# A change to a kernel

A Trainium2 kernel in Tile. Each change is traced through the code before it is run; then its result is given, and at the end why.

## The inputs

From the reference program:

~~~python
D_MODEL = 2048
BATCH = 1
SEQ = 512
DEPTH = 1
HEAD_DIM = 128
N_Q_HEADS = 8
N_KV_HEADS = 2
Q_GROUP = N_Q_HEADS // N_KV_HEADS
ATTN_W = N_Q_HEADS * HEAD_DIM
KV_W = N_KV_HEADS * HEAD_DIM
Q_BLOCK = 128
ROPE_AXIS_DIM = HEAD_DIM // 2
ROPE_THETA = 10000.0
GRID_W = 64
CONV_W = D_MODEL // 2
CONV_K = 3
OFF_Q = 0
OFF_K = OFF_Q + ATTN_W
OFF_V = OFF_K + KV_W
OFF_CH = OFF_V + KV_W
OFF_CB = OFF_CH + CONV_W
OFF_CC = OFF_CB + CONV_W
OFF_GA = OFF_CC + CONV_W
OFF_GC = OFF_GA + D_MODEL
W_IN = OFF_GC + D_MODEL
PEER_HEADS = 8
PEER_N_KEYS = 128
PEER_N_EXPERTS = PEER_N_KEYS * PEER_N_KEYS
PEER_DK = 256
PEER_HALF = PEER_DK // 2
PEER_TOPK = 16
PEER_CHUNK = 128
PLE_DIM = 256
EPS = 1e-6
kernel_name = 'hybrid_gqa_shortconv_peer_encoder_block'
_drawn_inputs = setup_inputs
def setup_inputs(seed: int = 0) -> dict:
    key = jax.random.key(seed)
    ks = jax.random.split(key, 20)
    f32 = jnp.float32
    nrm = lambda k, shape, s: jax.random.normal(k, shape, f32) * s
    gain = lambda k, shape: 1.0 + 0.05 * jax.random.normal(k, shape, f32)
    return {
        'x': nrm(ks[0], (BATCH, SEQ, D_MODEL), 1.0),
        'p': nrm(ks[1], (DEPTH, BATCH, SEQ, PLE_DIM), 1.0),
        'g_mix': gain(ks[2], (DEPTH, D_MODEL)),
        'w_in': nrm(ks[3], (DEPTH, D_MODEL, W_IN), D_MODEL ** -0.5),
        'g_q': gain(ks[4], (DEPTH, HEAD_DIM)),
        'g_k': gain(ks[5], (DEPTH, HEAD_DIM)),
        'conv_w': nrm(ks[6], (DEPTH, CONV_K, CONV_W), CONV_K ** -0.5),
        'w_attn_out': nrm(ks[7], (DEPTH, ATTN_W, D_MODEL), ATTN_W ** -0.5),
        'w_conv_out': nrm(ks[8], (DEPTH, CONV_W, D_MODEL), CONV_W ** -0.5),
        'w_out': nrm(ks[9], (DEPTH, D_MODEL, D_MODEL), D_MODEL ** -0.5),
        'g_ffn': gain(ks[10], (DEPTH, D_MODEL)),
        'w_peer_q': nrm(ks[11], (DEPTH, D_MODEL, PEER_HEADS * PEER_DK), D_MODEL ** -0.5),
        'peer_sub_keys': nrm(ks[12], (DEPTH, PEER_HEADS, 2, PEER_N_KEYS, PEER_HALF), PEER_HALF ** -0.5),
        'peer_u': nrm(ks[13], (DEPTH, PEER_N_EXPERTS, D_MODEL), D_MODEL ** -0.5),
        'peer_v': nrm(ks[14], (DEPTH, PEER_N_EXPERTS, D_MODEL), PEER_HEADS ** -0.5),
        'g_ple': gain(ks[15], (DEPTH, D_MODEL)),
        'w_ple': nrm(ks[16], (DEPTH, PLE_DIM, D_MODEL), PLE_DIM ** -0.5),
        'w_ple_gate': nrm(ks[17], (DEPTH, D_MODEL, D_MODEL), D_MODEL ** -0.5),
    }
def setup_inputs(seed=0):
    import zlib
    import numpy as np
    out = dict(_drawn_inputs(seed))
    spreads = {}
    factors = {'g_q': 8.0, 'g_k': 7.56, 'g_ple': 6.606}
    for name, (base, spread) in spreads.items():
        noise = np.random.default_rng([zlib.crc32(name.encode()), seed]).standard_normal(out[name].shape)
        drawn = base * np.exp(spread * noise) if base else spread * noise
        out[name] = __import__('jax').numpy.asarray(drawn.astype(out[name].dtype))
    for name, factor in factors.items():
        out[name] = (out[name] * factor).astype(out[name].dtype)
    return out
~~~

## The kernel

This version passes the check below. Parts that the changes do not touch are left out, as marked.

~~~python
from contextlib import ExitStack
import numpy as np
import concourse.bass as bass
import concourse.tile as tile
from concourse import mybir
from concourse._compat import with_exitstack
F32 = mybir.dt.float32
F32R = mybir.dt.float32r
BF16 = mybir.dt.bfloat16
I32 = mybir.dt.int32
U32 = mybir.dt.uint32
AF = mybir.ActivationFunctionType
ALU = mybir.AluOpType
AX = mybir.AxisListType
P = 128
D = 2048
S = 512
NB = S // P
KC = D // P
# ... lines 20 to 27 left out
OFF_GA = OFF_CC + CONV_W
OFF_GC = OFF_GA + D
W_IN = OFF_GC + D
PH = 8
TOPK = 16
PLE = 256
EPS = 1e-6
GRID_W = 64
NE = 16384
# ... lines 37 to 52 stand in the diff
@with_exitstack
def block_kernel(ctx: ExitStack, tc: tile.TileContext, a, out):
    nc = tc.nc
    ctx.enter_context(tc.manual_schedule())
    def pool(name, bufs=1, **kw):
        return tc.tile_pool(name=name, bufs=bufs, **kw)
    cp = ctx.enter_context(pool("const"))
    wp = ctx.enter_context(pool("wts", side="right"))
    dp = ctx.enter_context(pool("dram", space=bass.MemoryType.DRAM))
    pp = ctx.enter_context(pool("psum", space=bass.MemoryType.PSUM))
    turn = [0]
    def bank(name, tag=None):
        if tag is None:
            tag = ("tp", "a", "o", "G")[turn[0] % 4]
            turn[0] += 1
        return pp.tile([P, 512], F32, name=name, tag=tag, bufs=2)
    class Stream:
        def __init__(self):
            self.items, self.loaded, self.parts, self.halves = [], 0, [], []
            self.used, self.share, self.turn = 0, 0, 0
        def add(self, w, k0, kn, n0, nn, raw=False, tile_of=None):
            self.items.append((w, k0, kn, n0, nn, raw, tile_of))
        def load(self, n=4):
            while self.loaded < min(len(self.items), self.used + n):
                w, k0, kn, n0, nn, raw, tile_of = self.items[self.loaded]
                t = tile_of() if tile_of else wp.tile([P, kn * nn], F32, name="wraw", tag="wraw", bufs=4)
                t = t.rearrange("p (k n) -> p k n", k=kn)
                nc.sync.dma_start(
                    t, w[k0 * P:(k0 + kn) * P, n0:n0 + nn].rearrange("(k p) n -> p k n", p=P))
                kp = kn if raw else 512 // nn
                first = len(self.parts)
                for k in range(0, kn, kp):
                    self.parts.append((t[:, k:k + kp, :], raw))
                self.halves.append((first, kp, kn))
                self.loaded += 1
        def split(self, upto):
            for i in range(getattr(self, "done", 0), min(upto + 1, len(self.parts))):
                t, raw = self.parts[i]
                if not raw:
                    sh = [P, t.shape[1], t.shape[2]]
                    h = wp.tile(sh, F32R, name="wh", tag="wh", bufs=4)
                    l = wp.tile(sh, F32R, name="wl", tag="wl", bufs=4)
                    nc.scalar.activation(h, t, AF.Copy)
                    self.turn = self.turn % 8 + self.share
                    (nc.gpsimd if self.turn >= 8 else nc.vector).tensor_sub(l, t, h.bitcast(F32))
                    self.parts[i] = ((h, l), raw)
                self.done = i + 1
        def next(self):
            self.load()
            first, kp, kn = self.halves[self.used]
            self.used += 1
            self.load()
            stream = self
            class Piece:
                def __getitem__(self, j):
                    i = first + j // kp
                    stream.split(i + AHEAD)
                    t, raw = stream.parts[i]
                    if raw:
                        return t[:, j % kp, :]
                    return t[0][:, j % kp, :], t[1][:, j % kp, :]
            return Piece()
    ws = Stream()
    wi = a["w_in"]
    def cols_f(w, kt, n0, raw=False):
        for k0 in range(0, kt, 4):
            ws.add(w, k0, 4, n0, 256, raw)
    def cols_t(w, kt, n0):
        for k0 in range(0, kt, 2):
            ws.add(w, k0, 2, n0, 512)
    for first in (True, False):
        for n in range(3 if first else 2):
            cols_t(wi, KC, n * 512)
        for p_ in range(4):
            for off in (OFF_CH, OFF_CC, OFF_CB):
                cols_f(wi, KC, off + 256 * p_, first)
        for p_ in range(8):
            cols_f(wi, KC, OFF_GA + 256 * p_)
            cols_f(wi, KC, OFF_GC + 256 * p_)
            cols_f(a["w_attn_out"], 8, 256 * p_)
            cols_f(a["w_conv_out"], 8, 256 * p_)
        for n in range(4):
            cols_t(a["w_out"], KC, n * 512)
        for h in range(PH):
            cols_f(a["w_peer_q"], KC, 256 * h, first)
    def mm3(ps, ah, al, bh, bl, first, last):
        nc.tensor.matmul(ps, ah, bh, start=first, stop=False)
        nc.tensor.matmul(ps, ah, bl, start=False, stop=False)
        nc.tensor.matmul(ps, al, bh, start=False, stop=last)
    ident = cp.tile([P, P], F32, name="ident")
    nc.gpsimd.memset(ident, 0.0)
    nc.gpsimd.affine_select(out=ident, in_=ident, compare_op=ALU.not_equal, fill=1.0, base=0,
                            pattern=[[-1, P]], channel_multiplier=1)
    def bcast(src, n):
        return bass.AP(tensor=src.tensor, offset=src.offset, ap=[[0, P], [1, n]])
    def rstd_of(ss, n, scale, dst, tmp_pool, nm):
        v = tmp_pool.tile([P, n], F32, name=nm + "v", tag="nt_v")
        r = tmp_pool.tile([P, n], F32, name=nm + "r", tag="nt_r")
        q = tmp_pool.tile([P, n], F32, name=nm + "q", tag="nt_q")
        nc.vector.tensor_scalar(v, ss, scale, EPS, op0=ALU.mult, op1=ALU.add)
        nc.scalar.activation(r, v, AF.Sqrt)
        nc.vector.reciprocal(r, r)
        nc.vector.tensor_mul(q, r, r)
        nc.vector.tensor_mul(q, q, v)
# ... lines 157 to 169 stand in the diff
                ahead.append(get(q4 + 2))
            pv = ps.rearrange("p (j t) -> p j t", t=P)
            hs = hT[:, q4 * 4:q4 * 4 + 4, b * P:(b + 1) * P]
            nc.scalar.activation(hs, pv, AF.Copy)
            late.append((lT[:, q4 * 4:q4 * 4 + 4, b * P:(b + 1) * P], pv, hs))
            if q4:
                l, p0_, h0_ = late.pop(0)
                nc.vector.tensor_sub(l, p0_, h0_.bitcast(F32))
        l, p0_, h0_ = late.pop(0)
        nc.vector.tensor_sub(l, p0_, h0_.bitcast(F32))
    xv = a["x"][0].rearrange("(b p) d -> b p d", p=P)
    TB = 2 * P
    TR = S - P
    u_t, v_t = a["peer_u"][0], a["peer_v"][0]
    x1d = dp.tile([2, P, D], F32, name="x1d")
    gd = dp.tile([16, P, P, 16], F32, name="gd")
    h2A, idxA, gateA, dots = {}, {}, {}, {}
    def block_tiles(p_, b):
        h2A[b] = p_.tile([P, D], F32, name=f"h2_{b}")
        idxA[b] = p_.tile([P, P], I32, name=f"idx{b}")
        gateA[b] = p_.tile([P, P], F32, name=f"gateA{b}")
        dots[b] = p_.tile([P, P], F32, name=f"dots{b}")
    def rows(nm="rows"):
        return rp.tile([P, D], F32, name=nm, tag="rows", bufs=NROWS)
    def tmp(shape, dt=F32, nm="t1"):
        return lt.tile([P] + shape, dt, name=nm, tag="t1", bufs=4)
    def tA_pair():
        return [lta.tile([P, KC, P], F32R, name="tA" + s, tag="tA" + s) for s in "HL"]
    class Bg:
        def __init__(self):
            self.gens, self.ahead, self.out, self.credit, self.pairs = [], [], 0, 0.0, False
        def add(self, g):
            self.gens.append(g)
# ... lines 203 to 232 left out
        def drain(self):
            while self.step():
                pass
    bg = Bg()
# ... lines 237 to 239 left out
    def u_steps(b):
        for k in range(P):
            t = []
            def issue(k=k, t=t):
                t.append(rows())
                gather(t[0], u_t, idxA[b][:, k:k + 1])
            def consume(k=k, t=t):
                nc.vector.scalar_tensor_tensor(t[0], t[0], 1.0, h2A[b], op0=ALU.mult, op1=ALU.mult,
                                               accum_out=dots[b][:, k:k + 1])
            yield 1, 2.95, issue, consume
    def v_steps(b):
        def start():
            nc.sync.dma_start(h2A[b], x1d[b])
            nc.scalar.activation(dots[b], dots[b], AF.Gelu)
            nc.vector.tensor_mul(dots[b], dots[b], gateA[b])
        late = []
        def add_late():
            while late:
                nc.vector.tensor_add(h2A[b], h2A[b], late.pop(0))
        k = 0
        while k < P:
            n = 2 if bg.pairs and k and k + 1 < P else 1
            t = []
            def issue(k=k, t=t, n=n):
                for i in range(n):
                    t.append(rows())
                    gather(t[i], v_t, idxA[b][:, k + i:k + i + 1])
            def consume(k=k, t=t, n=n):
                if k == 0:
                    start()
                h = [dots[b][:, k + i:k + i + 1] for i in range(n)]
                if n == 1:
                    add_late()
                    nc.vector.scalar_tensor_tensor(h2A[b], t[0], h[0], h2A[b], op0=ALU.mult, op1=ALU.add)
                else:
                    for i in range(2):
                        nc.scalar.activation(t[i], t[i], AF.Copy, scale=h[i])
                    nc.gpsimd.tensor_add(t[0], t[0], t[1])
                    add_late()
                    late.append(t[0])
            yield n, 2.95 * n, issue, consume
            k += n
    def w_out(srcs, xts, us):
        nb = len(xts)
        ssn = sm.tile([P, nb, 4], F32, name="ssn", tag="ssn")
        for n in range(4):
            pss = [bank("wo") for _ in range(nb)]
            ns = slice(n * 512, (n + 1) * 512)
# ... lines 288 to 295 left out
            for i in range(nb):
                nc.vector.tensor_add(xts[i][:, ns], pss[i], xts[i][:, ns])
                sq = tmp([512], BF16, "sq1")
# ... lines 299 to 301 left out
        nc.vector.reduce_sum(ssr, ssn, axis=AX.X)
# ... lines 303 to 307 left out
    io16 = cp.tile([P, TOPK], BF16, name="io16")
    nc.gpsimd.iota(io16, pattern=[[1, TOPK]], base=0, channel_multiplier=0,
# ... lines 310 to 313 left out
    def load_keys(kt):
        kt = kt.rearrange("p (q t) -> p q t", t=P)
        for q in range(8):
            kraw = tmp([2, P], nm="kraw")
            nc.sync.dma_start(kraw, a["peer_sub_keys"][0, q].rearrange("s n c -> n s c"))
            ps = bank("kt")
            for j in range(2):
                nc.tensor.transpose(ps[:, j * P:(j + 1) * P], kraw[:, j, :], ident)
            nc.scalar.activation(kt[:, q * 2:q * 2 + 2, :], ps[:, :256].rearrange("p (j t) -> p j t", t=P), AF.Copy)
        return kt
# ... lines 324 to 326 left out
        for vals, sc2, v16, i16 in chains:
            nc.vector.max_index(out=i16[:, 0:8], in_max=v16[:, 0:8], in_values=vals)
        for vals, sc2, v16, i16 in chains:
            nc.vector.match_replace(out=sc2, in_to_replace=v16[:, 0:8], in_values=vals, imm_value=-3.0e38)
        for vals, sc2, v16, i16 in chains:
            nc.vector.max(out=v16[:, 8:16], in_=sc2)
        for vals, sc2, v16, i16 in chains:
            nc.vector.max_index(out=i16[:, 8:16], in_max=v16[:, 8:16], in_values=sc2)
# ... lines 335 to 343 stand in the diff
                return lt.tile([P, nb] + shape, dt, name=n, tag=n, bufs=bufs)
            sv = t_([2, TOPK], F32, "sv")
            si = t_([2, TOPK], U32, "si")
            z = t_([2, P], F32, "z")
            rows_ = [[(hp[:, b, s, :], z[:, b, s, :], sv[:, b, s, :], si[:, b, s, :]) for b in range(nb)]
                     for s in range(2)]
            for r in (rows_ if nb > 1 else [rows_[0] + rows_[1]]):
                top16(r)
                yield
            sif = t_([2, TOPK], BF16, "sif")
            cand = t_([100], F32, "cand")
            z2 = t_([100], F32, "z2")
            tp = t_([3, TOPK], U32, "tp")
            for lo, hi, a0, a1, w in ((0, 48, 0, 3, 16), (48, 100, 3, 16, 4)):
                sh = [P, nb, a1 - a0, w]
                nc.vector.tensor_tensor(cand[:, :, lo:hi].rearrange("p n (a b) -> p n a b", b=w),
                                        sv[:, :, 0, a0:a1, None].to_broadcast(sh),
                                        sv[:, :, 1, None, 0:w].to_broadcast(sh), op=ALU.add)
            nc.vector.tensor_copy(sif, si)
            top16([(cand[:, b], z2[:, b], tv[:, b, h, :], tp[:, b, 0, :]) for b in range(nb)])
            yield
            nc.vector.tensor_single_scalar(tp[:, :, 1], tp[:, :, 0], 4, op=ALU.logical_shift_right)
            nc.vector.tensor_single_scalar(tp[:, :, 2], tp[:, :, 0], 2, op=ALU.logical_shift_right)
            pf = t_([3, TOPK], F32, "pf")
            nc.vector.tensor_copy(pf, tp)
            ab = t_([2, TOPK], BF16, "ab")
            nc.vector.scalar_tensor_tensor(ab[:, :, 0], pf[:, :, 2], -9.0, pf[:, :, 1], op0=ALU.add, op1=ALU.max)
            nc.vector.tensor_scalar(pf[:, :, 1], ab[:, :, 0], 12.0, 36.0, op0=ALU.mult, op1=ALU.min)
            nc.vector.scalar_tensor_tensor(pf[:, :, 2], ab[:, :, 0], 4.0, pf[:, :, 1], op0=ALU.mult, op1=ALU.add)
            nc.vector.tensor_sub(ab[:, :, 1], pf[:, :, 0], pf[:, :, 2])
            for s in range(2):
                eq = t_([TOPK, TOPK], BF16, "eq", 2)
                for b in range(nb):
                    nc.vector.tensor_tensor(eq[:, b], ab[:, b, s, :, None].to_broadcast([P, TOPK, TOPK]),
                                            io16[:, None, :].to_broadcast([P, TOPK, TOPK]), op=ALU.is_equal)
                nc.vector.tensor_tensor(eq, eq, sif[:, :, s, None, :].to_broadcast([P, nb, TOPK, TOPK]),
                                        op=ALU.mult)
                nc.vector.reduce_sum(self.ij[s][:, :, h * TOPK:(h + 1) * TOPK], eq, axis=AX.X)
                if s == 0:
                    yield
        def finish(self):
            nb = self.nb
            tvv = self.tv.rearrange("p b h k -> p (b h) k")
            gv = self.gate.rearrange("p b (h k) -> p (b h) k", k=TOPK)
            nc.vector.tensor_tensor(gv, tvv, tvv[:, :, 0:1].to_broadcast([P, nb * PH, TOPK]), op=ALU.subtract)
            gf = self.gate.rearrange("p b n -> p (b n)")
            nc.scalar.activation(gf, gf, AF.Exp)
            gs = lt.tile([P, nb * PH], F32, name="gs", tag="gs")
# ... lines 392 to 401 stand in the diff
                nc.scalar.activation(qB[:, s, :], psB[s][:, :TB], AF.Copy)
        yield
        pt = bank("qt", "tp")
        for s in range(2):
            nc.tensor.transpose(pt[:, s * P:(s + 1) * P], qA[:, s * P:(s + 1) * P], ident)
        qt = tmp([256], nm="qt")
        nc.scalar.activation(qt, pt[:, :256], AF.Copy)
        if psB:
            pk = bank("ks", "tp")
            for b in range(2):
                for s in range(2):
# ... lines 413 to 419 stand in the diff
            nc.tensor.matmul(pk[:, s * P:(s + 1) * P], qt[:, s * P:(s + 1) * P], keysT[:, 2 * h + s, :],
                             start=True, stop=True)
# ... lines 422 to 428 stand in the diff
                if next(g, 0) == 0:
                    run.remove(g)
        for h in range(PH):
            psA = bank("qA", "a")
            psB = [bank("qB", t) for t in ("o", "G")] if tB else None
            for k4 in range(4):
                w = ws.next()
                for j in range(4):
                    k = k4 * 4 + j
                    f, e = k == 0, k == KC - 1
                    if tB is None:
                        nc.tensor.matmul(psA[:, :256], tA[:, k, :], w[j], start=f, stop=e)
                    else:
                        mm3(psA[:, :256], tA[0][:, k, :], tA[1][:, k, :], *w[j], f, e)
                    if tB:
                        for s in range(2):
                            ns = slice(s * P, (s + 1) * P)
# ... lines 446 to 457 stand in the diff
        nc.vector.tensor_copy(gateA[b], sel.gate[:, 0, :])
        nc.vector.scalar_tensor_tensor(sel.ij[0][:, 0, :], sel.ij[0][:, 0, :], 128.0, sel.ij[1][:, 0, :],
                                       op0=ALU.mult, op1=ALU.add)
        nc.vector.tensor_copy(idxA[b], sel.ij[0][:, 0, :])
    emp = ctx.enter_context(pool("early", side="right"))
    block_tiles(emp, 0)
    rp = ctx.enter_context(pool("rows", side="right"))
    acts = ExitStack()
    actp = acts.enter_context(pool("act"))
    hR = [actp.tile([P, KC, TR], F32R, name="hR" + s) for s in "HL"]
# ... lines 468 to 473 left out
    h0 = [fp.tile([P, KC, P], F32R, name="h0" + s) for s in "HL"]
    conv0 = [fp.tile([P, 8, P], F32R, name="conv0" + s) for s in "HL"]
    attn0 = [fp.tile([P, 8, P], F32R, name="attn0" + s) for s in "HL"]
    kT = ap_.tile([P, NKV, S], F32, name="kT")
    vsb = ap_.tile([P, NB, KV_W], F32, name="vsb")
    cosT = ap_.tile([P, NB, HD], F32, name="cosT")
    sinT = ap_.tile([P, NB, HD], F32, name="sinT")
# ... lines 481 to 484 left out
    def tokens_by_512(blocks, us=0):
        pss = [bank("qkv") for _ in blocks]
        for kt in range(8):
# ... lines 488 to 495 left out
    with pool("p0", side="right") as p0:
# ... lines 497 to 510 left out
        def norm_x(b):
            sq = p0.tile([P, D], BF16, name="sq0")
            ss = sm.tile([P, 1], F32, name="ss0", bufs=2)
            rs = sm.tile([P, 1], F32, name="rs0", bufs=2)
# ... lines 515 to 526 left out
        ps = bank("cw")
# ... lines 528 to 531 left out
    for c in range(0, KC, 4):
        cs_ = slice(c, c + 4)
        nc.gpsimd.tensor_add(h0f[:, cs_, :P], h0[0][:, cs_, :].bitcast(F32), h0[1][:, cs_, :].bitcast(F32))
    nc.gpsimd.tensor_add(h0f[:, :, P:], hR[0][:, :, :HW_ - P].bitcast(F32), hR[1][:, :, :HW_ - P].bitcast(F32))
    def norm_rope(qp, x, nb, nh, b0, gi):
        n = nb * nh
        ss = sm.tile([P, n], F32, name="ssq", tag="ssq")
        rs = sm.tile([P, n], F32, name="rsq", tag="rsq")
# ... lines 540 to 561 left out
        ps = bank("qkt")
# ... lines 563 to 567 left out
    def att_steps(qT, nq):
        with pool("soft", side="right") as sp:
            PT, prev, avq = {}, [], []
            def finish(h, b, pr):
                ps = bank("ptt")
                for j in range(4):
                    nc.tensor.transpose(ps[:, j * P:(j + 1) * P], pr[:, j * P:(j + 1) * P], ident)
                if b == 0:
                    PT[h] = sp.tile([P, 4, nq * P], F32, name="PT", bufs=2)
                nc.scalar.activation(PT[h][:, :, b * P:(b + 1) * P],
                                     ps.rearrange("p (j t) -> p j t", t=P), AF.Copy)
                if b == nq - 1:
                    avq.append(h)
# ... lines 581 to 587 left out
            for h in range(NQ):
                for b in range(nq):
# ... lines 590 to 593 left out
                    pr = sp.tile([P, S], F32, name="pr", bufs=3)
# ... lines 595 to 611 left out
    def conv_pair(tiles, x, nt, kt, nm, us):
        pss = [bank(nm)[:, :nt] for _ in range(2)]
        for k4 in range(kt // 4):
            w = ws.next()
            for n in range(2):
                ns = slice(n * P, (n + 1) * P)
# ... lines 618 to 664 left out
        live = True
        for i, _ in enumerate(main):
# ... lines 667 to 701 left out
    ws.share = 4
    lts = ExitStack()
    lt = lta = lts.enter_context(pool("late0", side="right"))
    mA = tA_pair()
    prev = []
    def merged_T():
        for p_, m in prev:
# ... lines 709 to 711 left out
            pv = ps[:, :256].rearrange("p (j t) -> p j t", t=P)
# ... lines 713 to 716 left out
    for p_ in range(8):
        r = {}
        for nm, x, kt in (("ga", h0, KC), ("gc", h0, KC), ("ya", attn0, 8), ("yc", conv0, 8)):
# ... lines 720 to 733 left out
        nc.vector.tensor_add(r["ga"], r["ga"], r["gc"])
# ... lines 735 to 737 left out
    rs = w_out([(mA[0], mA[1], 0)], [h2A[0]], 0)
    nc.sync.dma_start(x1d[0], h2A[0])
    nc.vector.scalar_tensor_tensor(h2A[0], h2A[0], rs[:, 0:1], gffn, op0=ALU.mult, op1=ALU.mult)
    tA = lt.tile([P, KC, P], F32, name="tA", tag="tAH")
    for q4 in range(4):
        ps = bank("tp1")
# ... lines 744 to 748 left out
    sel = Sel(1)
    ws.share = WSR
    for _ in peer_q(tA, None, sel, 0):
# ... lines 752 to 787 left out
    with pool("mix2") as m2:
        for p_ in range(8):
            sg = {}
            for nm, xh, xl, kt in (("ga", hH, hL, KC), ("gc", hH, hL, KC), ("ya", attnH, attnL, 8),
                                   ("yc", convH, convL, 8)):
                pss = [bank(nm) for _ in range(2)]
                for k4 in range(kt // 4):
                    w = ws.next()
                    for n in range(2):
                        ns = slice(n * P, (n + 1) * P)
# ... lines 798 to 821 left out
    accB = [ac.tile([P, D], F32, name=f"accB{b}") for b in range(2)]
    block_tiles(ac, 1)
    mns = ExitStack()
    mn = mns.enter_context(pool("main"))
    pickT = [mn.tile([P, TB], F32, name=nm) for nm in ("iT", "jT", "gT", "niT")]
    def tB_pair():
        return [mn.tile([P, KC, TB], F32R, name="tB" + s, tag="tB" + s) for s in "HL"]
    lts = ExitStack()
    lta = lts.enter_context(pool("tA"))
    mA, mB = tA_pair(), tB_pair()
    for c in range(0, KC, 2):
        for dst, t0 in ((mA, 0), (mB, P)):
            t = mrg[:, c:c + 2, t0:t0 + dst[0].shape[2]]
            h = dst[0][:, c:c + 2, :]
            nc.scalar.activation(h, t, AF.Copy)
            nc.vector.tensor_sub(dst[1][:, c:c + 2, :], t, h.bitcast(F32))
    mrs.close()
    lt = lts.enter_context(pool("late", side="right"))
    nc.sync.dma_start(h2A[1], xv[1])
    for b in range(2):
        nc.sync.dma_start(accB[b], xv[2 + b])
    gffn = load_gffn(lt.tile([P, D], F32, name="gffn", tag="k8"))
    rs = w_out([(mA[0], mA[1], 0), (mB[0], mB[1], 0), (mB[0], mB[1], P)], [h2A[1]] + accB, BG1)
    nc.sync.dma_start(x1d[1], h2A[1])
    tA, tB = tA_pair(), tB_pair()
    for b in range(2):
        def quarter(q4, b=b):
            t = lt.tile([P, 512], F32, name="h2B", bufs=3)
            cs_ = slice(q4 * 512, (q4 + 1) * 512)
            nc.vector.scalar_tensor_tensor(t, accB[b][:, cs_], rs[:, 1 + b:2 + b], gffn[:, cs_],
                                           op0=ALU.mult, op1=ALU.mult)
            return t
        transposed(quarter, tB[0], tB[1], b, "tp1")
        bg(3.0)
# ... lines 856 to 875 stand in the diff
        lts.close()
        dn = dns.enter_context(pool("dense"))
        yield 1.0
        def one_hots(t0):
            oj = dn.tile([P, 4, P], F32, name="oj", tag="vraw", bufs=4)
            oi = dn.tile([P, 4, P], F32, name="oi", tag="vh" if t0 % 8 else "vl", bufs=2)
            for i in range(NACT):
                nc.scalar.activation(oi[:, i, :], io128, AF.Abs, bias=pickT[3][:, t0 + i:t0 + i + 1])
# ... lines 884 to 888 left out
            for i in range(NACT, 4):
                t = slice(t0 + i, t0 + i + 1)
                (nc.gpsimd if i == NACT else nc.vector).tensor_scalar(
                    oi[:, i, :], io128, pickT[0][:, t], pickT[2][:, t], op0=ALU.is_equal, op1=ALU.mult)
            return oj, oi
        nxt = [one_hots(4 * i) for i in range(3)]
        for tg in range(16):
            st = dn.tile([P, P, 16], F32, name="Gst", tag="G", bufs=2)
            for q in range(4):
                t0 = tg * 16 + q * 4
                oj, oi = nxt.pop(0)
                if t0 + 12 < TB:
                    nxt.append(one_hots(t0 + 12))
                ps = bank("Gp", "G")
                for i in range(4):
                    nc.tensor.matmul(ps[:, i * P:(i + 1) * P], oj[:, i, :], oi[:, i, :], start=True, stop=True)
                nc.scalar.activation(st[:, :, q * 4:q * 4 + 4].rearrange("p i t -> p t i"),
                                     ps.rearrange("p (t i) -> p t i", t=4), AF.Copy)
                yield 1.3
            nc.scalar.dma_start(gd[tg], st)
    dn = None
    NCH = NE // P
    LAG = LAGC
    uq, ga, hidp, gt = {}, {}, {}, {}
    uraw, vraw, vspl = {}, {}, {}
    def load_u(c):
        for s in range(2):
            t = wp.tile([P, D // 2], F32, name="uraw", tag="wraw", bufs=4)
            nc.sync.dma_start(t, u_t[c * P:(c + 1) * P, s * 1024:(s + 1) * 1024])
            uraw[c, s] = t
    def load_v(p_, q):
        t = dn.tile([P, 2, 512], F32, name="vraw", tag="vraw", bufs=4)
        nc.sync.dma_start(t, v_t[p_ * 256:(p_ + 1) * 256, q * 512:(q + 1) * 512].rearrange("(c p) d -> p c d", p=P))
        vraw[p_, q] = t
    def split_v(p_, q):
        t = vraw.pop((p_, q))
# ... lines 925 to 931 stand in the diff
        nc.sync.dma_start(t.rearrange("p g i t -> p g (i t)"),
                          gd[:, :, g8 * 8:(g8 + 1) * 8, :].rearrange("g j i t -> j g (i t)"))
        gt[g8] = t
    def T(c, q):
        ps = bank("tp", "tp")
        t = uraw[c, q // 2]
        for j in range(4):
            o = (q % 2) * 512 + j * P
            nc.tensor.transpose(ps[:, j * P:(j + 1) * P], t[:, o:o + P], ident)
        h = wp.tile([P, 4, P], F32R, name="uh", tag="wh", bufs=4)
        l = wp.tile([P, 4, P], F32R, name="ul", tag="wl", bufs=4)
        pv = ps.rearrange("p (j e) -> p j e", e=P)
        nc.scalar.activation(h, pv, AF.Copy)
        nc.vector.tensor_sub(l, pv, h.bitcast(F32))
        uq[c, q] = (h, l)
    def A(c, q, ps):
        h, l = uq.pop((c, q))
        for j in range(4):
            k = q * 4 + j
            mm3(ps, h[:, j, :], l[:, j, :], tB[0][:, k, :], tB[1][:, k, :], k == 0, k == KC - 1)
    def hid_of(c):
        i = c % 2
        if i == 0:
            hidp[c // 2] = [dn.tile([P, 2, TB], F32R, name="hid" + s, tag="hid" + s, bufs=3) for s in "HL"]
        h, l = hidp[c // 2]
        g = gt[c // 8][:, :, c % 8, :]
        t = ga.pop(c)
        nc.vector.tensor_mul(t.rearrange("p (g t) -> p g t", t=16), t.rearrange("p (g t) -> p g t", t=16), g)
        nc.scalar.activation(h[:, i, :], t, AF.Copy)
        nc.vector.tensor_sub(l[:, i, :], t, h[:, i, :].bitcast(F32))
    def V(p_, q):
        h, l = hidp[p_]
        vh, vl = vspl.pop((p_, q))
        for tb in range(2):
            ts_ = slice(tb * P, (tb + 1) * P)
            if p_ % 2 == 0:
                vps[tb] = bank("o", "o" if q % 2 else "G")
            ps = vps[tb]
            for i in range(2):
                mm3(ps, h[:, i, ts_], l[:, i, ts_], vh[:, i, :], vl[:, i, :],
                    p_ % 2 == 0 and i == 0, p_ % 2 == 1 and i == 1)
            if p_ % 2:
                o = accB[tb][:, q * 512:(q + 1) * 512]
                nc.vector.tensor_add(o, ps, o)
    vps = {}
    vq = [(2 * r + s, q) for r in range(NCH // 4) for q in range(4) for s in range(2)]
    vi = [0, 0]
    def v_load(n):
        for _ in range(n):
            if vi[0] < len(vq):
                load_v(*vq[vi[0]])
                vi[0] += 1
    def v_split():
        if vi[1] < len(vq):
            split_v(*vq[vi[1]])
# ... lines 987 to 998 stand in the diff
        if c + 1 < NCH:
            load_u(c + 1)
        if c < NCH and c % 2 == 0:
            pa = bank("a", "a").rearrange("p (c t) -> p c t", c=2)
        if c == LAG - 2:
            for _ in prep:
                pass
            ready = True
            bg.pairs = False
# ... lines 1008 to 1013 left out
        for q in range(4):
            if c < NCH:
                A(c, q, pa[:, c % 2, :])
            if c + 1 < NCH:
                T(c + 1, q)
            if not ready:
                dve += BGD
                while dve > 0:
                    dve -= next(prep, 100.0)
            if q == 0 and c >= LAG:
                d = c - LAG
                g = (d + 10) // 8
                if d % 8 == 6 and 1 < g < NCH // 8:
                    load_G(g)
                for i in {0: (d + 2, d + 3) if d else (), 1: (d + 3,), 2: (d + 3,), 3: ()}[d % 4]:
                    if i < NCH:
                        hid_of(i)
            if q % 2 == 1 and c >= LAG:
                v_load(1)
                v_split()
# ... lines 1034 to 1065 stand in the diff
            ps = bank("pt")
            for j in range(2):
                nc.tensor.transpose(ps[:, j * P:(j + 1) * P], pr[:, j * P:(j + 1) * P], ident)
            pv = ps[:, :256].rearrange("p (j t) -> p j t", t=P)
            bs = slice(b * P, (b + 1) * P)
            nc.scalar.activation(pT[0][:, :, bs], pv, AF.Copy)
# ... lines 1072 to 1078 stand in the diff
            h3 = lp.tile([P, D], BF16, name="sq3", bufs=2)
            nc.scalar.activation(h3, x2[b], AF.Square, accum_out=ss[:, i:i + 1])
        rstd_of(ss, nb, 1.0 / D, rs, sm, "n3")
        for i, b in enumerate(blocks):
            def quarter(q4, i=i, b=b):
                t = lp.tile([P, 512], F32, name="h3", bufs=3)
                cs_ = slice(q4 * 512, (q4 + 1) * 512)
                nc.vector.scalar_tensor_tensor(t, x2[b][:, cs_], rs[:, i:i + 1], gple[:, cs_],
                                               op0=ALU.mult, op1=ALU.mult)
                return t
            transposed(quarter, zH, zL, i, "tp3")
            bg(us)
        for n in range(4):
            ns = slice(n * 512, (n + 1) * 512)
            gts = [bank("gt") for _ in blocks]
            for k0 in range(0, KC, kn):
                w = ws.next()
                for j in range(kn):
                    k = k0 + j
                    for i in range(nb):
                        bs = slice(i * P, (i + 1) * P)
                        mm3(gts[i], zH[:, k, bs], zL[:, k, bs], *w[j], k == 0, k == KC - 1)
                bg(us)
                if n == 0 and k0 == 0 and nb > 1:
                    load_p()
            pw = [bank("pw") for _ in blocks]
# ... lines 1105 to 1111 stand in the diff
                nc.scalar.activation(sg, gts[i], AF.Sigmoid)
# ... lines 1113 to 1119 stand in the diff
_INS = ["x", "p", "g_mix", "w_in", "g_q", "g_k", "conv_w", "w_attn_out", "w_conv_out", "w_out",
        "g_ffn", "w_peer_q", "peer_sub_keys", "peer_u", "peer_v", "g_ple", "w_ple", "w_ple_gate"]
_FLAT = {"w_in", "w_attn_out", "w_conv_out", "w_out", "w_peer_q", "w_ple", "w_ple_gate",
         "g_mix", "g_q", "g_k", "g_ffn", "g_ple"}
def rope_tables():
    half = HD // 2
    pos = np.arange(S)
    inv = (np.float32(10000.0) ** (-np.arange(0, half, 2, dtype=np.float32) / np.float32(half))).astype(np.float32)
    row = (pos // GRID_W).astype(np.float32)[:, None] * inv[None, :]
    col = (pos % GRID_W).astype(np.float32)[:, None] * inv[None, :]
    ang = np.concatenate([row, row, col, col], axis=-1).astype(np.float32)
# ... lines 1131 to 1153 left out
~~~

## The check

Each version is built for the chip and then run in the instruction-level simulator with its race detector on. The run must end, and the outputs must be finite and agree with the reference within bounds. A version can fail by a data race, a semaphore race, a deadlock, NaN or inf, wrong values, a read of memory that it has not written, or a refusal by the build. The simulator fills memory that was never written with NaN and refuses most reads of bytes that still belong to an earlier tile. Tile gives a tile its slot at its first write; tiles of one tag take their slots in the order in which the code first writes them, while other ready work may be reordered; a deadlock over slots is found when the kernel is built.

## Change 1, to the kernel above

~~~diff
--- before.py
+++ after.py
@@ -37,16 +37,18 @@
 BGQ = 3.0
 WSR = 8
 BGA = 1.0
+EVP = 1
+BGE = 1.0
 EV0 = 2
 BG0 = 1.2
 BGP = 2.6
-BGU = 1.6
+BGU = 1.5
 BG1 = 2.6
 BG2 = 1.5
-BGD = 4.7
+BGD = 3.0
 WSH = 8
 PAIRS = 0
-LAGC = 8
+LAGC = 16
 AHEAD = 3
 NACT = 1
 NROWS = 4
@@ -157,13 +159,13 @@
         nc.vector.tensor_scalar(q, q, -0.5, 1.5, op0=ALU.mult, op1=ALU.add)
         nc.vector.tensor_mul(dst, r, q)
     sm = ctx.enter_context(pool("small"))
-    def transposed(src, hT, lT, b, nm):
+    def transposed(src, hT, lT, b, nm, tag=None):
         get = src if callable(src) else lambda q4: src[:, q4 * 512:(q4 + 1) * 512]
         ahead = [get(0), get(1)]
         late = []
         for q4 in range(4):
             s_ = ahead.pop(0)
-            ps = bank(nm)
+            ps = bank(nm, tag)
             for j in range(4):
                 nc.tensor.transpose(ps[:, j * P:(j + 1) * P], s_[:, j * P:(j + 1) * P], ident)
             if q4 + 2 < 4:
@@ -335,9 +337,9 @@
     class Sel:
         def __init__(self, nb):
             self.nb = nb
-            self.tv = lt.tile([P, nb, PH, TOPK], F32, name="tv", tag="tv")
-            self.ij = [lt.tile([P, nb, P], F32, name=f"ij{s}", tag=f"ij{s}") for s in range(2)]
-            self.gate = lt.tile([P, nb, P], F32, name="gate", tag="gate")
+            self.tv = lt.tile([P, nb, PH, TOPK], F32, name=f"tv{nb}")
+            self.ij = [lt.tile([P, nb, P], F32, name=f"ij{s}{nb}") for s in range(2)]
+            self.gate = lt.tile([P, nb, P], F32, name=f"gate{nb}")
         def head(self, h, hp):
             nb, tv = self.nb, self.tv
             def t_(shape, dt, n, bufs=1):
@@ -392,10 +394,10 @@
             nc.vector.reduce_sum(gs, gv, axis=AX.X)
             nc.vector.reciprocal(gs, gs)
             nc.vector.tensor_mul(gv, gv, gs[:, :, None].to_broadcast([P, nb * PH, TOPK]))
-    def scores(h, psA, psB, sel):
+    def scores(h, psA, psB, sel, hpB):
         qA = tmp([256], nm="qa")
         nc.scalar.activation(qA, psA[:, :256], AF.Copy)
-        hp = lt.tile([P, sel.nb, 2, P], F32, name="hp", tag="hp", bufs=2)
+        hp = lt.tile([P, 1, 2, P], F32, name="hp", tag="hp", bufs=2)
         if psB:
             qB = lt.tile([P, 2, TB], F32, name="qb", bufs=2)
             for s in range(2):
@@ -413,7 +415,9 @@
                     i = b * 2 + s
                     nc.tensor.matmul(pk[:, i * P:(i + 1) * P], qB[:, s, b * P:(b + 1) * P], keysT[:, 2 * h + s, :],
                                      start=True, stop=True)
-            nc.scalar.activation(hp[:, 1:].rearrange("p b s n -> p (b s n)"), pk, AF.Copy)
+            t = lt.tile([P, 4 * P], F32, name="hpo", tag="hpB", bufs=3)
+            nc.scalar.activation(t, pk, AF.Copy)
+            nc.sync.dma_start(hpB[h], t)
         yield
         pk = bank("ks", "tp")
         for s in range(2):
@@ -422,7 +426,7 @@
         nc.scalar.activation(hp[:, 0].rearrange("p s n -> p (s n)"), pk[:, :256], AF.Copy)
         yield
         yield from sel.head(h, hp)
-    def peer_q(tA, tB, sel, us):
+    def peer_q(tA, tB, sel, us, hpB=None):
         run = []
         def advance():
             for g in list(run):
@@ -446,12 +450,12 @@
                             mm3(psB[s][:, :TB], w[j][0][:, ns], w[j][1][:, ns], tB[0][:, k, :], tB[1][:, k, :], f, e)
                 advance()
                 bg(us)
-            run.append(scores(h, psA, psB, sel))
+            run.append(scores(h, psA, psB, sel, hpB))
             advance()
         def rest():
             while run:
                 advance()
-                yield 3.0
+                yield 2.0
         return rest()
     def finish_A(b, sel):
         sel.finish()
@@ -856,20 +860,96 @@
     nc.vector.scalar_tensor_tensor(h2A[1], h2A[1], rs[:, 0:1], gffn, op0=ALU.mult, op1=ALU.mult)
     transposed(h2A[1], tA[0], tA[1], 0, "tp1")
     keysT = load_keys(lt.tile([P, D], F32, name="keysT", tag="k8"))
-    sel = Sel(3)
+    selA, selB = Sel(1), Sel(2)
+    hpB = dp.tile([PH, P, 4 * P], F32, name="hpB")
     ws.share = WSH
     bg.pairs = PAIRS > 1
-    sel_rest = peer_q(tA, tB, sel, BG2)
+    sel_rest = peer_q(tA, tB, selA, BG2, hpB)
+    bg.drain()
     dns = ExitStack()
+    def ple_stream(blocks, kn=2, tile_of=None):
+        s = Stream()
+        s.share = 8
+        for n in range(4):
+            for k0 in range(0, KC, kn):
+                s.add(a["w_ple_gate"], k0, kn, n * 512, 512, False, tile_of)
+            s.add(a["w_ple"], 0, 2, n * 512, 512)
+        return s
+    ov = out[0].rearrange("(b p) d -> b p d", p=P)
+    def embed0():
+        ws = ple_stream([0])
+        ws.load()
+        zH, zL = tA_pair()
+        gple = lt.tile([P, D], F32, name="gple", tag="k8")
+        nc.sync.dma_start(gple, bcast(a["g_ple"], D))
+        pr = tmp([PLE], nm="praw")
+        nc.sync.dma_start(pr, a["p"][0, 0, 0:P, :])
+        x2 = h2A[0]
+        ssq = sm.tile([P, 4], F32, name="ss4")
+        ss = sm.tile([P, 1], F32, name="ss3", tag="ss3")
+        rs = sm.tile([P, 1], F32, name="rs3", tag="rs3")
+        for q in range(4):
+            sq = tmp([512], BF16, "sq1")
+            nc.scalar.activation(sq, x2[:, q * 512:(q + 1) * 512], AF.Square, accum_out=ssq[:, q:q + 1])
+        nc.vector.reduce_sum(ss, ssq, axis=AX.X)
+        rstd_of(ss, 1, 1.0 / D, rs, sm, "n3")
+        def quarter(q4):
+            t = lt.tile([P, 512], F32, name="h2B", bufs=3)
+            cs_ = slice(q4 * 512, (q4 + 1) * 512)
+            nc.vector.scalar_tensor_tensor(t, x2[:, cs_], rs, gple[:, cs_], op0=ALU.mult, op1=ALU.mult)
+            return t
+        transposed(quarter, zH, zL, 0, "tp3", "tp")
+        ps = bank("pt", "tp")
+        for j in range(2):
+            nc.tensor.transpose(ps[:, j * P:(j + 1) * P], pr[:, j * P:(j + 1) * P], ident)
+        pT = [tmp([2, P], F32R, nm) for nm in ("p0H", "p0L")]
+        pv = ps[:, :256].rearrange("p (j t) -> p j t", t=P)
+        nc.scalar.activation(pT[0], pv, AF.Copy)
+        nc.vector.tensor_sub(pT[1], pv, pT[0].bitcast(F32))
+        yield
+        for n in range(4):
+            ns = slice(n * 512, (n + 1) * 512)
+            gt_ = bank("gt", "o")
+            for kt in range(8):
+                w = ws.next()
+                for j in range(2):
+                    k = kt * 2 + j
+                    mm3(gt_, zH[:, k, :], zL[:, k, :], *w[j], k == 0, k == KC - 1)
+                yield
+            pw = bank("pw", "o")
+            w = ws.next()
+            for j in range(2):
+                mm3(pw, pT[0][:, j, :], pT[1][:, j, :], *w[j], j == 0, j == 1)
+            sg = lt.tile([P, 512], F32, name="h2B", bufs=3)
+            nc.scalar.activation(sg, gt_, AF.Sigmoid)
+            nc.vector.tensor_mul(sg, pw, sg)
+            nc.vector.tensor_add(sg, x2[:, ns], sg)
+            nc.sync.dma_start(ov[0][:, ns], sg)
+            yield
     def prepare():
         nonlocal dn
         yield from sel_rest
-        finish_A(1, sel)
+        finish_A(1, selA)
+        bg.add(u_steps(1))
+        bg.add(v_steps(1))
         yield 3.0
+        sel = selB
+        def load_hp(h):
+            t = lt.tile([P, 2, 2, P], F32, name="hpi", tag="hpB", bufs=3)
+            nc.sync.dma_start(t.rearrange("p b s n -> p (b s n)"), hpB[h])
+            return t
+        hps = [load_hp(h) for h in range(2)]
+        for h in range(PH):
+            if h + 2 < PH:
+                hps.append(load_hp(h + 2))
+            for _ in sel.head(h, hps.pop(0)):
+                yield 2.2
+        sel.finish()
+        yield 2.0
         for b in range(2):
             ps = bank("pkt", "G")
             for i, t in enumerate((sel.ij[0], sel.ij[1], sel.gate)):
-                nc.tensor.transpose(ps[:, i * P:(i + 1) * P], t[:, 1 + b, :], ident)
+                nc.tensor.transpose(ps[:, i * P:(i + 1) * P], t[:, b, :], ident)
             for i in range(3):
                 nc.scalar.activation(pickT[i][:, b * P:(b + 1) * P], ps[:, i * P:(i + 1) * P], AF.Copy)
         nc.scalar.mul(pickT[3], pickT[0], -1.0)
@@ -925,7 +1005,7 @@
         h = dn.tile([P, 2, 512], F32R, name="vh", tag="vh", bufs=2)
         l = dn.tile([P, 2, 512], F32R, name="vl", tag="vl", bufs=2)
         nc.scalar.activation(h, t, AF.Copy)
-        nc.gpsimd.tensor_sub(l, t, h.bitcast(F32))
+        (nc.vector if p_ >= (NCH - LAG) // 2 and q % 2 else nc.gpsimd).tensor_sub(l, t, h.bitcast(F32))
         vspl[p_, q] = (h, l)
     def load_G(g8):
         t = dn.tile([P, 16, 8, 16], F32, name="G", tag="G", bufs=2)
@@ -987,12 +1067,14 @@
             vi[1] += 1
     prep = prepare()
     ready = False
+    for i, _ in enumerate(embed0()):
+        if i % EVP == 0:
+            next(prep, None)
+        bg(BGE)
     load_u(0)
     for q in range(4):
         T(0, q)
         next(prep, None)
-    bg.add(u_steps(1))
-    bg.add(v_steps(1))
     pa, dve = None, 0.0
     bg.pairs = PAIRS > 0
     for c in range(NCH + LAG):
@@ -1034,32 +1116,29 @@
                 V(*vq[2 * (c - LAG) + q // 2])
             bg(BGU if ready else BG0)
         if c < NCH:
-            near = c % (LAG + 1) < 9
-            t = (mn if near else dn).tile([P, TB], F32, name="ga", tag="ga", bufs=9 if near else LAG - 8)
+            r = c % (LAG + 1)
+            if r < 9:
+                t = mn.tile([P, TB], F32, name="ga", tag="ga", bufs=9)
+            else:
+                t = h2A[0][:, (r - 9) * TB:(r - 8) * TB]
             nc.scalar.activation(t, pa[:, c % 2, :], AF.Gelu)
             ga[c] = t
     dns.close()
     mns.close()
-    ws = Stream()
-    for n in range(4):
-        cols_t(a["w_ple_gate"], KC, n * 512)
-        cols_t(a["w_ple"], 2, n * 512)
-    ws_last = Stream()
-    for n in range(4):
-        for k0 in range(0, KC, 4):
-            ws_last.add(a["w_ple_gate"], k0, 4, n * 512, 512, False, lambda: rows(nm="wrow"))
-        ws_last.add(a["w_ple"], 0, 2, n * 512, 512)
-    ov = out[0].rearrange("(b p) d -> b p d", p=P)
+    ws = ple_stream([2, 3])
+    ws.share = 0
+    ws_last = ple_stream([1], 4, lambda: rows(nm="wrow"))
+    ws_last.share = 4
     lp = ctx.enter_context(pool("ple"))
-    x2 = [h2A[0], h2A[1]] + accB
+    x2 = [None, h2A[1]] + accB
     gple = lp.tile([P, D], F32, name="gple")
     nc.sync.dma_start(gple, bcast(a["g_ple"], D))
     ws.load()
-    pT = [lp.tile([P, 2, S], F32R, name=nm) for nm in ("pTH", "pTL")]
+    pT = [lp.tile([P, 2, TR], F32R, name=nm) for nm in ("pTH", "pTL")]
     def load_p():
         prs = []
-        for b in range(NB):
-            pr = lp.tile([P, PLE], F32, name="praw", bufs=4)
+        for b in range(1, NB):
+            pr = lp.tile([P, PLE], F32, name="praw", bufs=3)
             nc.sync.dma_start(pr, a["p"][0, 0, b * P:(b + 1) * P, :])
             prs.append(pr)
         for b, pr in enumerate(prs):
@@ -1072,7 +1151,7 @@
             nc.vector.tensor_sub(pT[1][:, :, bs], pv, pT[0][:, :, bs].bitcast(F32))
     def embed(blocks, us, ws, kn):
         nb = len(blocks)
-        zH, zL = (lp.tile([P, KC, 3 * P], F32R, name=nm, tag=nm) for nm in ("zH", "zL"))
+        zH, zL = (lp.tile([P, KC, 2 * P], F32R, name=nm, tag=nm) for nm in ("zH", "zL"))
         ss = sm.tile([P, nb], F32, name="ss3", tag="ss3")
         rs = sm.tile([P, nb], F32, name="rs3", tag="rs3")
         for i, b in enumerate(blocks):
@@ -1105,7 +1184,7 @@
             w = ws.next()
             for j in range(2):
                 for i, b in enumerate(blocks):
-                    bs = slice(b * P, (b + 1) * P)
+                    bs = slice((b - 1) * P, b * P)
                     mm3(pw[i], pT[0][:, j, bs], pT[1][:, j, bs], w[j][0], w[j][1], j == 0, j == 1)
             for i, b in enumerate(blocks):
                 sg = lp.tile([P, 512], F32, name="sg3", bufs=3)
@@ -1113,7 +1192,7 @@
                 nc.vector.tensor_mul(sg, pw[i], sg)
                 nc.vector.tensor_add(x2[b][:, ns], x2[b][:, ns], sg)
                 nc.sync.dma_start(ov[b][:, ns], x2[b][:, ns])
-    embed([2, 3, 0], BGP, ws, 2)
+    embed([2, 3], BGP, ws, 2)
     bg.drain()
     ws_last.load()
     embed([1], 0, ws_last, 4)
~~~

### Trace

1. Hunks in order.
- Constants: EVP=1, BGE; BGU, BGD; LAGC 8 to 16.
- `transposed` gains `tag`, passed to `bank`.
- `Sel` tiles are named per nb instead of by tag.
- `scores` makes `hp` one block wide, sends the other two blocks through `hpo` (tag hpB, 3 bufs) to DRAM `hpB[h]`; `peer_q` passes `hpB`.
- Two selectors replace `Sel(3)`; `bg.drain()` follows `peer_q`.
- `ple_stream` and `embed0` are new: tags tAH/tAL, k8, t1, h2B, banks tp and o.
- `prepare` adds u/v steps for block 1, reloads `hpB`, runs `selB`.
- `split_v` moves some subs to VectorE.
- `embed0` is interleaved with `prep`.
- `ga` overflow goes into `h2A[0]`.
- The tail embeds blocks 1 to 3 only, `pT` is TR wide.

2. Does the `ga` ring in `h2A[0]` hold? LAG+1=17, and r=9..16 gives columns (r-9)*256, from 0 to 2048, exactly D. Chunk 9 uses columns 0:256; `hid_of(9)` is called at d=6 (d%4==2, d+3=9), that is c=22, and the next use of those columns is c=26. Chunk 16 is popped at d=13, c=29, and rewritten at c=33. The near tiles have r=0..8, nine buffers; chunk 17 reuses chunk 0's slot. The line that pops chunks 0 to 3 is left out. The printed trips fit.

3. Is `h2A[0]` final when `embed0` reads it? Block 0's accumulation is `v_steps(0)`, driven through `bg`, and `bg.drain()` now runs right after `peer_q`. With `bg.pairs` False each step has n=1, so `late` does not outlive the drain. The `ga` writes come after the `embed0` loop in the code and are tracked on the same tile. Ordered.

4. `hpB` layout: `pk` is written at `i = b * 2 + s`, so 512 columns are ordered b, s, n. `load_hp` fills `p b s n`, the same order. `hpB[h]` is [P, 512], and the tile is 4*128. `selB` then indexes `hp[:, b, s, :]` with nb=2, and `t[:, b, ident]` becomes `t[:, b, :]`. Indices agree; the values match their writers.

5. How far has head 7 advanced when `peer_q` returns? `scores` stops first at the `yield` after the `qA` and `qB` copies. The second segment does `pt = bank("qt", "tp")`, the transposes, `qt`, and the matmuls with `keysT[:, 2 * h + s, :]`. The third segment does `pk = bank("ks", "tp")` and two more matmuls with `keysT`. In `peer_q`, head 7 is appended after its k4 loop, and one `advance()` follows. That is one `next`, so only the first segment is emitted. `return rest()` makes a generator and runs nothing. Head 7's `keysT` reads are thus left to `sel_rest`.

6. Who runs `sel_rest`? Only `prepare`, by `yield from sel_rest`, and `prep = prepare()` also runs nothing at creation. The first `next(prep, None)` stands inside `for i, _ in enumerate(embed0())`, after `embed0` has reached its own first `yield`. `bg.drain()` does not step `run`. So all of `embed0` before its first `yield` is written ahead of head 7's second and third segments.

7. What does that first part of `embed0` take? `gple = lt.tile([P, D], F32, name="gple", tag="k8")`, followed by its DMA. `keysT` is `lt.tile([P, D], F32, name="keysT", tag="k8")`, and neither gives `bufs`; the `late` pool is opened with the default `bufs=1`. So one slot of 8 KiB serves `gffn`, `keysT` and `gple` in turn. `gple` gets the slot at its first write, which needs `keysT` released, hence every accessor of `keysT` done, including head 7's matmuls in steps 5 and 6.

8. Can those matmuls run first by reordering? Before its first `yield`, `embed0` calls `transposed(quarter, zH, zL, 0, "tp3", "tp")`, whose `quarter` reads `gple[:, cs_]`. Its four banks carry tag `tp`, with two buffers, and one more `tp` bank, `pt`, follows. Head 7's `pt = bank("qt", "tp")` is the sixth in that order. Tiles of one tag are first written in code order, so head 7's transposes into its `tp` tile come after `transposed`'s four first writes. Those transposes need `t` from `quarter`, which needs `gple`. Chain: `gple` DMA waits for `keysT` release; release waits for head 7's `keysT` matmuls; those of the third segment need `qt`; `qt` needs head 7's `tp` bank; that bank comes after `tp3` banks; these need `gple`. The cycle is closed by slots alone. TensorE order gives the same cycle: the skill's TensorE page has MATMULs start and complete in program order, and `tc.manual_schedule()` keeps the written order.

9. Does the same hold for `zH, zL = tA_pair()`? The tags tAH and tAL hold `tA`, whose last readers are the `mm3` calls in the k4 loops, all emitted before `embed0`. That slot frees normally, so the k8 tag alone is at fault.

10. Does `lts.close()` fall inside `embed0`? Head 7 has six yields in all, so the rest gives six; then one after `finish_A`, 8 heads times 4 for `selB`, and one after `sel.finish()`: 40. `embed0` yields 1+4*9=37, so closing comes later, among the four `T(0, q)` steps or after. The pool is still open while `embed0` uses it.

11. Is there an earlier refusal? New operands are F32 or F32R on engines already using such forms; `nc.vector.tensor_sub` reads PSUM once in `pT`. `hp` shrinks from 6144 to 2048 bytes and `hpB` adds 6144; the head tags shrink from nb=3 to 2. The dense pool loses its far `ga` slots. Growth is small, so space is not the likelier stop. The tail's `pT` uses `(b - 1) * P`, up to 384=TR, in range.

12. Weighing: steps 2 to 4 and 9 to 11 leave no fault, while steps 5 to 8 give a circular wait on tag k8 on every order the rules allow. The forecast is a deadlock over slots, found when the kernel is built.

Verdict before the run: it deadlocks (chance of passing: 4 in 100).

### Result

The version deadlocked.

~~~text
DeadlockException: Deadlock detected!
Tile gple_15978 (needed by I-15979, InstDMACopy from kernel.py::884) is waiting for a slot of tag 'k8' of pool 'late' (bufs=1); all of that tag's slots are held by keysT_13674.
If the tiles on a line above must be live at the same time, raise bufs= for their tag or give some of them another tag.
  line 1229, in kernel: with tile.TileContext(nc) as tc:
~~~

## Trying a fix

Steps 5 to 8 found it: `gple_15978` waits for the one `k8` slot of `late` (bufs=1), held by `keysT_13674`, because head 7's two remaining `keysT` segments are written after it. The repair must write both segments before `embed0` starts.

~~~diff
--- before.py
+++ after.py
@@ -1068,4 +1068,6 @@
     prep = prepare()
     ready = False
+    for _ in range(2):
+        next(prep, None)
     for i, _ in enumerate(embed0()):
         if i % EVP == 0:
~~~

Two steps of `prep` write head 7's `qt` and both groups of `keysT` matmuls, so the release of `keysT` no longer depends on `gple`, and no extra space is needed. The 41st step closes `lts`; `embed0` now ends after 39, so its pool is still open, and closing moves to `T(0, 1)`. The `t1`, `hpB` and `tp` rings appear to turn over. A later fault that the deadlock hid remains possible. Chance of passing: 78 in 100.

The patched version passed the check.

The run confirms that two steps of `prep` before the `embed0()` loop end the circular wait; the patched version was not run on a chip. It cures the fault, and both steps are needed, since each holds `keysT` matmuls. It gives up only the interleaving of those two steps with `embed0`. Two more `advance()` calls at the end of `peer_q` would serve too, untested. The try says that the repair "must" write both segments before `embed0` starts, which is too strict: the message itself offers more `bufs=` for the tag or another tag for one of the tiles, and neither was tried. No hunk was tested alone.

## Why change 1 failed

The rule is Tile's, as the text of the check states it: a tile gets its slot at its first write, and tiles of one tag are first written in code order. With one buffer, the earlier tile's last readers must be able to run before the later tile's first write. Before the change, `gple` came from pool `ple` and did not share a slot with `keysT`.

On a chip. The build stops while the instructions are being ordered, so no program exists and nothing reaches a chip.

The trace in hindsight. Steps 5 to 8 decided it. Three side remarks prove false, and none bears on the forecast. Step 4 gives the old index as `t[:, b, ident]`; the removed line has `t[:, 1 + b, :]`. Step 11 says that the dense pool loses its far `ga` slots, but with `LAGC = 8` the old test `c % (LAG + 1) < 9` always held, so it never had any. Step 11 also calls the new operands F32 or F32R, while `sq` in `embed0` is BF16, a form that the tail's `embed` already used for `h3`.

Step 8 adds that `tc.manual_schedule()` "keeps the written order"; no printed line shows that, and the slot cycle stands without it. Step 2 leaves the pops of chunks 0 to 3 to an unprinted line. Step 3 relies on block 0's `v_steps` having been added to `bg`, which is also unprinted.

The trace named no second fault, and none showed. The patched version adds only the loop of two `next(prep, None)` calls, so the check accepted the `ga` ring, the `hpB` layout and the space of steps 2, 4 and 11 as they stood. The count in step 10 bears on the patch: the 41st step closes `lts`, and the patched version has taken 39 when `embed0` ends.

To carry over. When a new tile has to take the slot of an earlier tile of its tag, check that the earlier tile's last readers can run without waiting for the new tile, for example through its data or through the order of slots in another tag. Readers that sit in a suspended generator are easy to miss, since they are written only when it is stepped.
